# A change to a kernel

A Trainium2 kernel in raw Bass. Each change is traced through the code before it is run; then its result is given, and at the end why.

## The inputs

From the reference program:

~~~python
D_MODEL = 1024
BATCH = 1
SEQ = 256
DEPTH = 2
GRID_W = 64
CTX_LEN = 256
N_MOD = 9
D_FF = 2816
EPS = 1e-6
ROPE_BASE = 10000.0
RET_WIDTH = D_MODEL // 2
RET_HEADS = 4
RET_HEAD_DIM = RET_WIDTH // RET_HEADS
RET_CHUNK = 128
S5_WIDTH = D_MODEL - RET_WIDTH
S5_GROUP = 16
S5_GROUPS = S5_WIDTH // S5_GROUP
S5_STATE = 64
S5_DT_MIN = 0.001
S5_DT_MAX = 0.1
AB_IN_WIDTH = 4 * RET_WIDTH + S5_WIDTH
NA_HEADS = 16
NA_HEAD_DIM = D_MODEL // NA_HEADS
NA_KH_MAX = 8
NA_KW = 16
NA_QBLOCK_W = 16
NA_KSPAN_W = 2 * NA_KW
NEG_INF = -1e30
kernel_name = "hybrid_retention_s5_natten_macaron_dit"
~~~

The reference program's inputs, by name, type and shape:

~~~text
x: float32 [1, 256, 1024]
c: float32 [1, 1024]
ctx: float32 [1, 256, 1024]
c_ctx: float32 [1024]
w_mod: float32 [2, 1024, 9216]
b_mod: float32 [2, 9216]
norm_g: float32 [2, 3, 1024]
ffn_w1: float32 [2, 2, 1024, 5632]
ffn_w2: float32 [2, 2, 2816, 1024]
w_in_ab: float32 [1, 1024, 2560]
w_out_ab: float32 [1, 1024, 1024]
ret_decay_logit: float32 [1, 2, 4]
s5_lam_re: float32 [1, 2, 32, 64]
s5_lam_im: float32 [1, 2, 32, 64]
s5_log_dt: float32 [1, 2, 32]
s5_b_re: float32 [1, 2, 32, 64, 16]
s5_b_im: float32 [1, 2, 32, 64, 16]
s5_c_re: float32 [1, 2, 32, 16, 64]
s5_c_im: float32 [1, 2, 32, 16, 64]
s5_d: float32 [1, 512]
s5_glu_w: float32 [1, 512, 512]
s5_glu_b: float32 [1, 512]
na_w_qkv: float32 [1, 1024, 3072]
na_w_o: float32 [1, 1024, 1024]
na_rpb: float32 [1, 16, 15, 31]
final_g: float32 [1024]
~~~

## The kernel

This version passes the check below. Parts that the changes do not touch are left out, as marked.

~~~python
from contextlib import ExitStack
import numpy as np
import concourse.bass as bass
from concourse import mybir
F32 = mybir.dt.float32
F32R = mybir.dt.float32r
ALU = mybir.AluOpType
ACT = mybir.ActivationFunctionType
AX = mybir.AxisListType
P = 128
D = 1024
KT = D // P
NCTX = 256
NLAT = 256
T = NCTX + NLAT
# ... lines 16 to 35 left out
BASE, SIZE, ORDER = {}, {}, []
_n = 0
for _name, _count in SEGMENTS:
    BASE[_name], SIZE[_name] = _n, _count
    ORDER.append(_name)
    _n += _count
TILES = _n
MOD_BESIDE = {"ffn0.up0": (8, 2, 1, 5), "ffn0.down0": (18, 1, 0, 4), "ffn0.up1": (22, 2, 0, 5),
              "ffn1.up0": (32, 2, 1, 5), "ffn1.down0": (42, 1, 0, 4), "ffn1.up1": (46, 2, 0, 5),
              "ffn2.up0": (56, 2, 1, 5), "ffn2.down0": (66, 1, 0, 4), "ffn2.up1": (70, 2, 0, 1)}
MOD_LOADS = {}
_at = [0, 0]
for _name in ORDER:
    if _name in MOD_BESIDE:
        MOD_LOADS[_name] = tuple(_at)
# ... lines 51 to 56 stand in the diff
MAGIC = 1.5 * 2 ** 23
LN2_HI, LN2_LO = 0.693359375, -2.12194440e-4
TWO_PI = float(np.nextafter(np.float32(2 * np.pi), np.float32(0)))
# ... lines 60 to 91 left out
def weight_tiles(x):
    tiles = np.zeros((TILES, P, 2048), np.float32)
# ... lines 94 to 102 left out
    w_in = column_tiles(x["w_in_ab"][0], 256)
    put("s5_in", w_in[8:])
    put("ret_in", w_in[:8])
    put("glu", column_tiles(x["s5_glu_w"][0], 256))
    put("ab_out", column_tiles(x["w_out_ab"][0], 256))
    qkv = column_tiles(x["na_w_qkv"][0], 256)
    for n, segment in enumerate(("na_q", "na_k", "na_v")):
        put(segment, qkv[4 * n:4 * n + 4])
    put("na_out", column_tiles(x["na_w_o"][0], 256))
    return tiles
def laid_out(x):
    out = {"tiles": weight_tiles(x)}
    out["h"] = np.concatenate([x["ctx"][0], x["x"][0]]).T.reshape(KT, P, T).transpose(1, 0, 2)
    cond = np.stack([x["c_ctx"], x["c"][0]])
    out["cond"] = np.repeat(cond.reshape(1, 2 * D), P, 0)
    out["columns"] = np.concatenate(
# ... lines 119 to 124 stand in the diff
                      .reshape(KT, P, KT, 2 * P))
    def by_state(a):
        return a.reshape(2, 16, 2, 64).transpose(2, 3, 1, 0).reshape(P, 32)
    dt = np.repeat(x["s5_log_dt"][0][:, :, None], 64, 2)
    out["s5_rows"] = np.stack([by_state(a) for a in (x["s5_lam_re"][0], x["s5_lam_im"][0], dt)], 1).reshape(P, 96)
    skip = np.zeros((32, 16, 32), np.float32)
    skip[np.arange(32), :, np.arange(32)] = x["s5_d"][0].reshape(16, 32).T
    out["s5_skip"] = skip.reshape(32, 512)
    b = np.stack([x["s5_b_re"][0], x["s5_b_im"][0]]).reshape(2, 2, 16, 2, 64, 16)
    out["s5_b"] = b.transpose(3, 4, 0, 2, 1, 5).reshape(P, 1024)
    c = np.stack([x["s5_c_re"][0], x["s5_c_im"][0]]).reshape(2, 2, 16, 2, 16, 64)
    out["s5_c"] = c.transpose(3, 5, 0, 2, 1, 4).reshape(P, 1024)
    out["decay"] = np.repeat(x["ret_decay_logit"][0].reshape(1, 8), P, 0)
    p, hd, r, c = np.ogrid[0:P, 0:NH, 0:6, 0:GRID_W]
    at = hd * RELH * RELW + (5 - p // GRID_W + r) * RELW - 48 + p % GRID_W + c
    rpb = x["na_rpb"].reshape(-1)
# ... lines 141 to 146 stand in the diff
        def sbuf(name, shape, dt=F32, scope=ctx):
            return scope.enter_context(nc.sbuf_tensor(name, shape, dt))
        const = sbuf("const", [P, C_END])
# ... lines 150 to 159 left out
        w_raw = sbuf("w_raw", [P, 2, 2048])
        w_hi = sbuf("w_hi", [P, 2, 2048], F32R)
        w_lo = sbuf("w_lo", [P, 2, 2048], F32R)
# ... lines 163 to 171 left out
        sq = sbuf("sq", [P, 2, T])
        sq_acc = sbuf("sq_acc", [P, T])
        stat = sbuf("stat", [P, 2 * 2 * 2 * (P + 1)])
        scaled = sbuf("scaled", [P, 2, T])
        normed = sbuf("normed", [P, 2, T])
# ... lines 177 to 243 left out
        const_in, ident_in, columns_in, cond_in = sem("const_in"), sem("ident_in"), sem("columns_in"), sem("cond_in")
        set_done = sem("set_done")
        cond_ready = sem("cond_ready")
        w_in = [sem("w_in0"), sem("w_in1")]
        hi_ready, lo_ready = sem("hi_ready"), sem("lo_ready")
        pe_done = sem("pe_done")
        ps_free = [sem("ps_free0"), sem("ps_free1")]
        mod_in = [sem("mod_in0"), sem("mod_in1")]
        h_in = [sem(f"h_in{n}") for n in range(KT // 2)]
        start_in = [sem(f"start_in{n}") for n in range(KT)]
        start_even, start_hi, start_lo = sem("start_even"), sem("start_hi"), sem("start_lo")
        start_product, start_copied, start_turned = sem("start_product"), sem("start_copied"), sem("start_turned")
        start_gain = sem("start_gain")
        mod_summed, mod_ready = sem("mod_summed"), sem("mod_ready")
        sil_ready, g_split = sem("sil_ready"), sem("g_split")
        sq_ready, sq_summed = sem("sq_ready"), sem("sq_summed")
        total_ready, std_ready = sem("total_ready"), sem("std_ready")
        rstd_ready, rstd_spread = sem("rstd_ready"), sem("rstd_spread")
        scaled_ready, a_hi_ready = sem("scaled_ready"), sem("a_hi_ready")
        a_ready, gain_ready = sem("a_ready"), sem("gain_ready")
        half_done, h_half, sq_part, half_summed = sem("half_done"), sem("h_half"), sem("sq_part"), sem("half_summed")
        open_hi, open_lo = sem("open_hi"), sem("open_lo")
        g_hi_ready, normed_lat = sem("g_hi_ready"), sem("normed_lat")
        dve_chain = sem("dve_chain")
        final_ready = sem("final_ready")
        s5_sem = {n: sem("s5_" + n) for n in (
# ... lines 270 to 272 left out
        ret_sem = {n: sem("ret_" + n) for n in (
            "loads", "gam_in", "qk", "swapped", "rope", "gam", "exp1", "slope", "least", "cross", "exp2", "mask", "s", "p", "o",
            "osq", "kept", "gated", "sum", "std", "rstd", "spread", "mixed", "cast", "mix", "y_split", "ymix")}
        na_sem = {n: sem("na_" + n) for n in (
# ... lines 277 to 282 stand in the diff
        FFN_AT = [slice(t0, T) for t0 in FFN_T0[:3]] + [LAST_AT]
        NORM_T0 = (0, 0, 0, 0, 0, NCTX, NCTX)
        AFTER_NORM = ("ffn0.up0", "s5_in", "ffn1.up0", "ffn2.up0", "na_k", "ffn3.up0")
        def width(segment):
            if "down" in segment:
                return BLOCKS[int(segment[-1])] * P
            return 4 * 256 if segment == "glu" else 2048
        def g_base(segment):
            return 22 * int(segment[3]) + (BLOCKS[0] if segment.endswith("1") else 0)
        def segment_of(n):
            for s in ORDER:
                if BASE[s] <= n < BASE[s] + SIZE[s]:
# ... lines 295 to 326 left out
        prob = [scaled[:, 0], scaled[:, 1], normed[:, 0], normed[:, 1]]
        decay_of = [sq[:]] + [decay[:, n] for n in range(3)]
        cross_of = [prod[:, 0:512]] + [cross[:, n] for n in range(3)]
        ahead = [scaled[:, 0], scaled[:, 1], normed[:, 0], normed[:, 1]]
        hsq = [sq[:, 0], sq[:, 1], normed[:, 0], normed[:, 1]]
# ... lines 332 to 334 left out
        def early(value, n):
            return isinstance(value, int) and value < n
        def mod_at(segment, it, slot):
            first, per, begin, count = MOD_BESIDE.get(segment, (0, 0, 0, 0))
            if slot >= per or early(it, begin):
                return None
# ... lines 341 to 346 stand in the diff
            return j // 2, j % 2, 2 * (j % 2)
        def q_(name):
# ... lines 349 to 366 left out
        def mixer_loads(sp, segment):
            if segment == "ffn0.down0":
                sp.dma_start(pt[:, 0:3, :].rearrange("p a c -> p (a c)"), i["s5_rows"]).then_inc(s5_sem["rows"], 16)
                sp.dma_start(lgam, i["decay"]).then_inc(ret_sem["gam_in"], 16)
            if segment == "ret_in":
                sp.wait_ge(pe_done, BASE["s5_in"])
                sp.dma_start(lag[:], i["lags"]).then_inc(ret_sem["loads"], 16)
                sp.wait_ge(s5_sem["b"], 2)
                sp.dma_start(skip[:].rearrange("p q c -> p (q c)"), i["s5_skip"]).then_inc(s5_sem["skip"], 16)
            if segment == "ffn1.up0":
                sp.wait_ge(ret_sem["ymix"], 4)
                sp.dma_start(cond[:].rearrange("p v c -> p (v c)"), i["cond"]).then_inc(cond_in, 16)
            if segment in BIAS_BESIDE:
                sp.wait_ge(pe_done, BASE["na_k"])
                n = 8 * BIAS_BESIDE.index(segment)
                sp.dma_start(bias[:, n:n + 8].rearrange("p h r c -> p (h r c)"), i["na_bias"][:, n * 384:(n + 8) * 384]
                             ).then_inc(na_sem["bias"], 16)
        @block.sync
        def _(sp):
            def fetch_mod(segment, it, slot):
                u = mod_at(segment, it, slot)
                if u is None:
                    return
                per, begin = MOD_BESIDE[segment][1:3]
                sp.wait_ge(mod_ready, u if per == 1 or early(it, begin + 1) else u - 1)
                src = i["w_mod"][bass.ds(u, 1)].rearrange("a p c -> (a p) c")
                sp.dma_start(mod_raw[:, slot].rearrange("p a c -> p (a c)"), src).then_inc(mod_in[slot], 16)
            def fetch_weights(n, size, slot):
                if not early(n, 2):
# ... lines 396 to 404 stand in the diff
                        fetch_weights(n + 1, width(segment), 1 - slot)
# ... lines 406 to 411 stand in the diff
            sp.dma_start(columns[:], i["columns"]).then_inc(columns_in, 16)
            for n in range(KT // 2):
                sp.dma_start(h[:, 2 * n:2 * n + 2, :].rearrange("p k t -> p (k t)"),
                             i["h"][:, 2 * n:2 * n + 2, :].rearrange("p k t -> p (k t)")).then_inc(h_in[n], 16)
            sp.dma_start(const[:, C_IDENT:C_IDENT + P], i["const"][:, C_IDENT:C_IDENT + P]).then_inc(ident_in, 16)
# ... lines 417 to 422 left out
                fetch_start(m)
            sp.dma_start(const[:, P:C_END], i["const"][:, P:C_END]).then_inc(const_in, 16)
# ... lines 425 to 430 stand in the diff
                    sp.wait_ge(mod_ready, FIRST_UNITS)
                if segment == "ffn0.down1":
# ... lines 433 to 440 stand in the diff
            for k in range(KT):
                sp.wait_ge(final_ready, k + 1)
                sp.dma_start(out[k], out_t[:, k, :]).then_inc(out_stored, 16)
# ... lines 444 to 454 stand in the diff
                def finish(it, slot):
                    act.wait_ge(pe_done, BASE[segment] + 2 * it + slot + 1)
                    nc.scalar.activation(sil[:, slot, t0:T], ps[slot][:, 0, t0:T], ACT.Silu).then_inc(sil_ready, 1)
                    act.wait_ge(ps_free[slot], BASE[segment] // 2 + it + 1)
                    g = g_hi[:, bass.ds(2 * it + slot, 1), FFN_AT[int(segment[3])]].rearrange("p a t -> p (a t)")
                    nc.scalar.activation(g, gated[:, slot, t0:T], ACT.Copy).then_inc(g_hi_ready, 1)
                def body(it, last):
                    for slot in range(2):
# ... lines 463 to 468 stand in the diff
                    finish(0, 1)
# ... lines 470 to 476 stand in the diff
                t0 = NORM_T0[k_norm]
                per = 1 if "down" in last_h_tile(k_norm) else 2
# ... lines 479 to 484 left out
                nc.scalar.activation(sq[:, slot, t0:T], h[:, bass.ds(k, 1), t0:T].rearrange("p a t -> p (a t)"),
                                     ACT.Square).then_inc(sq_ready, 1)
            def down(segment):
                nxt = segment_of(BASE[segment] + SIZE[segment])
                k_norm = NORM_BESIDE.get(segment)
                tiles = SIZE[segment]
                def step(t, slot, first=False):
                    if segment == "ab_out" and t == 0:
                        pass
                    elif not (isinstance(t, int) and t == tiles - 1):
                        split_hi(BASE[segment] + t + 1, width(segment), 1 - slot)
                    elif nxt:
                        split_hi(BASE[segment] + t + 1, width(nxt), 0)
                    if k_norm and not first:
                        if "down" in segment:
                            square(k_norm, t - 1, 1 - slot)
                        else:
# ... lines 502 to 517 stand in the diff
                        prepare(0)
                else:
                    for t in range(tiles):
                        step(t, t % 2, t == 0)
            def halved_norm(k_norm):
                n = BASE[AFTER_NORM[k_norm]]
                last = range(norm_first(k_norm), KT)
                def square_half(k, half):
# ... lines 526 to 531 left out
                    ins = nc.scalar.activation(sq[:, k % 2, b:e], h[:, k, b:e], ACT.Square)
# ... lines 533 to 542 left out
                nc.scalar.activation(warm[:], eps[:], ACT.Sqrt)
                for k in last:
                    square_half(k, 0)
                root(0)
                for k in range(3):
                    high(k, 0)
                act.wait_ge(w_in[1], 8 * (n + 2))
                act.wait_ge(pe_done, n)
                nc.scalar.activation(w_hi[:, 1, 0:1024], w_raw[:, 1, 0:1024], ACT.Copy).then_inc(open_hi, 1)
                for k in last:
                    square_half(k, 1)
                high(3, 0)
                nc.scalar.activation(w_hi[:, 1, 1024:2048], w_raw[:, 1, 1024:2048], ACT.Copy).then_inc(hi_ready, 1)
# ... lines 556 to 577 left out
            def begin():
                def start_rows(m):
# ... lines 580 to 582 left out
                    nc.scalar.activation(start_row[:, m % 2, :], bank[m % 2][:, 0:2 * P], ACT.Copy).then_inc(start_copied, 1)
# ... lines 584 to 588 left out
                for n in range(KT // 2):
# ... lines 590 to 592 left out
                    nc.scalar.activation(scaled[:, n % 2, :], h[:, 2 * n, :], ACT.Square).then_inc(start_even, 1)
# ... lines 594 to 596 left out
                act.wait_ge(w_in[0], 16)
                nc.scalar.activation(w_hi[:, 0, 0:512], w_raw[:, 0, 0:512], ACT.Copy).then_inc(start_hi, 1)
                nc.scalar.activation(w_hi[:, 0, 512:2048], w_raw[:, 0, 512:2048], ACT.Copy).then_inc(hi_ready, 1)
# ... lines 600 to 627 left out
                    nc.scalar.activation(lg[2], lg[1], ACT.Ln, bias=ones[:, 0:1]).then_inc(ret_sem["exp1"], 1)
            def mixer0():
                S, R = s5_sem, ret_sem
# ... lines 631 to 638 stand in the diff
                            ins = nc.scalar.activation(
                                us[32 * s:32 * s + 32, 8 * j + q:8 * j + q + 5:4, :],
                                ps[j][32 * q:32 * q + 32, :, s::4], ACT.Copy)
                    ins.then_inc(S["us_act"], 1)
                def evacuate(j):
                    n = base + j
                    act.wait_ge(pe_done, n + 1)
                    p = ps[j % 2]
                    if j < 4:
                        nc.scalar.activation(qk[:, 2 * j:2 * j + 2, :], p[:, :, :], ACT.Copy).then_inc(R["qk"], 1)
                    elif j < 6:
                        nc.scalar.activation(vtok[:, :, (j - 4) * 256:(j - 3) * 256],
                                             p.rearrange("p a (b c) -> p (a b) c", b=2), ACT.Copy).then_inc(ps_free[j % 2], 1)
# ... lines 652 to 688 left out
                def turned(pair):
                    act.wait_ge(S["turned"], pair + 1)
                    nc.scalar.activation(vt[:, pair % 2].rearrange("p a b -> p (a b)"), bank[1 + pair % 2][:],
                                         ACT.Copy).then_inc(S["vt"], 1)
                def kernel_rows(pair):
# ... lines 694 to 697 left out
                    for s in range(4):
                        at = 224 * ql + 32 * (3 - s)
                        ins = nc.scalar.activation(kt[32 * s:32 * s + 32, b % 2, ql, :], ps_sum[0:32, at:at + P], ACT.Copy)
# ... lines 701 to 706 left out
                                                   bank[0][32 * t:32 * t + 32, q * P:(q + 1) * P], ACT.Gelu_apprx_tanh)
                    ins.then_inc(S["gelu"], 1)
                angles(0)
# ... lines 710 to 716 stand in the diff
                turned(1)
                def slopes(hd):
                    act.wait_ge(R["loads"], 16)
                    act.wait_ge(R["gam"], 2)
                    act.wait_ge(S["v" if hd == 0 else "y"], 16)
                    nc.scalar.activation(decay_of[hd][:, 0, :], lag[:], ACT.Copy, scale=lg[4][:, 4 + hd:5 + hd]).then_inc(R["slope"], 1)
# ... lines 723 to 728 left out
                def keep(hd):
                    act.wait_ge(R["o"], hd + 1)
                    nc.scalar.activation(hsq[hd], ps_sum[:], ACT.Square).then_inc(R["osq"], 1)
                    nc.scalar.activation(heads[:, hd, :], ps_sum[:], ACT.Copy).then_inc(R["kept"], 1)
                def sigmoids(j):
                    act.wait_ge(pe_done, BASE["glu"] + j + 1)
# ... lines 735 to 738 left out
                for b in range(8):
                    if b:
# ... lines 741 to 747 stand in the diff
                        turned(2 * b + 2)
                        turned(2 * b + 3)
# ... lines 750 to 780 left out
                for hd in range(4):
                    act.wait_ge(R["mixed"], hd + 1)
                    nc.scalar.activation(a_hi[:, 4 + hd, :], heads[:, hd, :], ACT.Copy).then_inc(R["cast"], 1)
                down("ab_out")
            def mixer1():
                N = na_sem
                norm(4)
                for segment in ("na_k", "na_q", "na_v"):
                    for j in range(4):
# ... lines 790 to 792 left out
                        act.wait_ge(pe_done, n + 1)
# ... lines 794 to 815 left out
                def copy_turned(j):
# ... lines 817 to 820 left out
                    nc.scalar.activation(prob_t[:, at:at + 2, :], ps[1][:, :, :], ACT.Copy).then_inc(N["copied"], 1)
                def high(tile):
                    act.wait_ge(N["o"], 4 * tile + 4)
                    nc.scalar.activation(
                        a_hi[:, tile, LAST_AT].rearrange("p (r c) -> p r c", c=GRID_W),
                        bank[tile % 2][:, 0:NLAT].rearrange("p (r c) -> p r c", c=GRID_W)[:, :, ::-1],
                        ACT.Copy).then_inc(N["hi"], 1)
# ... lines 828 to 849 left out
        def _(dve):
            chain = [0]
            def link(ins):
# ... lines 853 to 862 stand in the diff
                    c, v = n // 2, n % 2
                    if between and n == 2:
# ... lines 865 to 870 left out
                at = bass.ds(2 * u, 2)
# ... lines 872 to 882 left out
            def up(segment):
                t0 = FFN_T0[int(segment[3])]
                opens = segment in AFTER_NORM
# ... lines 886 to 889 left out
                def low(j, slot):
                    dve.wait_ge(g_hi_ready, g_base(segment) + j + 1)
                    hi, lo = [x[:, bass.ds(j, 1), FFN_AT[int(segment[3])]].rearrange("p a t -> p (a t)") for x in (g_hi, g_lo)]
                    nc.vector.tensor_tensor(lo, gated[:, slot, t0:T], hi.bitcast(F32), ALU.subtract).then_inc(g_split, 1)
                def body(it, last):
                    for slot in range(2):
                        nxt = width(segment) if not (last and slot) else width(segment_of(BASE[segment] + SIZE[segment]))
                        def between():
                            if not early(2 * it + slot, 1):
                                low(2 * it + slot - 1, 1 - slot)
# ... lines 900 to 905 stand in the diff
                    low(0, 0)
                    gating(0, 1)
                else:
# ... lines 909 to 915 stand in the diff
            def residual(n, slot, at, pair, t0, gated_by=gate):
                dve.wait_ge(pe_done, n + 1)
                for m in range(pair):
                    for half, b, e in halves(t0):
                        ins = nc.vector.scalar_tensor_tensor(
                            h[:, bass.ds(at + m, 1), b:e].rearrange("p a t -> p (a t)"),
                            ps[slot][:, m, b:e], gated_by[:, half, bass.ds(at + m, 1)],
                            h[:, bass.ds(at + m, 1), b:e].rearrange("p a t -> p (a t)"), ALU.mult, ALU.add)
                ins.then_inc(ps_free[slot], 1)
            def down(segment):
# ... lines 926 to 932 left out
                nxt = segment_of(BASE[segment] + SIZE[segment])
                def body(it, last):
                    for slot in range(2):
                        n = BASE[segment] + 2 * it + slot
                        def between():
                            if not (last and slot):
                                split_lo(n + 1, width(segment), 1 - slot)
                            elif nxt:
                                split_lo(n + 1, width(nxt), 1 - slot)
                        mod_beside(segment, it, slot, between)
                        if segment == "ffn0.down1" and 2 * it + slot < KT - 1:
                            prepare(2 * it + slot + 1)
                        if segment == "ffn0.down0" and last and slot:
# ... lines 946 to 951 stand in the diff
                else:
                    with dve.Fori(0, SIZE[segment] // 2 - 1) as it:
                        body(it, False)
                body(SIZE[segment] // 2 - 1, True)
            def halved_norm(k_norm):
# ... lines 957 to 965 left out
                def root_mean_half(half):
# ... lines 967 to 970 left out
                    parts = bank[half][:, 0:12].rearrange("p (n t) -> p t n", t=4)
# ... lines 972 to 975 left out
                def scale(k, half):
                    b, e = HALVES[half][1:]
                    if k >= 4:
                        dve.wait_ge(a_ready, made(k_norm, k - 4, half))
                    nc.vector.scalar_tensor_tensor(ahead[k % 4][:, b:e], h[:, k, b:e], gain[:, half, k:k + 1],
                                                   bank[half][:, b:e], ALU.mult, ALU.mult).then_inc(scaled_ready, 1)
                def low(k, half):
                    b, e = HALVES[half][1:]
                    dve.wait_ge(a_hi_ready, made(k_norm, k, half))
                    nc.vector.scalar_tensor_tensor(a_lo[:, k, b:e], ahead[k % 4][:, b:e],
                                                   modv[:, col(k_norm, 0) + k, half:half + 1],
                                                   a_hi[:, k, b:e].bitcast(F32), ALU.add, ALU.subtract).then_inc(a_ready, 1)
# ... lines 988 to 1002 left out
                dve.wait_ge(pe_done, n)
# ... lines 1004 to 1007 left out
                nc.vector.tensor_tensor(w_lo[:, 1, 0:1024], w_raw[:, 1, 0:1024], w_hi[:, 1, 0:1024].bitcast(F32),
                                        ALU.subtract).then_inc(open_lo, 1)
                low(3, 0)
                root_mean_half(1)
                dve.wait_ge(hi_ready, n + 2)
                nc.vector.tensor_tensor(w_lo[:, 1, 1024:2048], w_raw[:, 1, 1024:2048], w_hi[:, 1, 1024:2048].bitcast(F32),
                                        ALU.subtract).then_inc(lo_ready, 1)
# ... lines 1015 to 1021 left out
            def norm(k_norm):
# ... lines 1023 to 1034 left out
                def scale(k):
                    if k >= 4:
                        dve.wait_ge(a_ready, KT * PART_BASE[k_norm] + k - 3)
# ... lines 1038 to 1044 left out
                for k in range(KT):
                    dve.wait_ge(a_hi_ready, KT * PART_BASE[k_norm] + k + 1)
                    nc.vector.scalar_tensor_tensor(a_lo[:, k, LAST_AT], ahead[k % 4][:, NCTX:T],
                                                   modv[:, col(k_norm, 0) + k, 1:2],
                                                   a_hi[:, k, LAST_AT].bitcast(F32), ALU.add, ALU.subtract).then_inc(a_ready, 1)
# ... lines 1050 to 1053 left out
            def begin():
                def scale(k):
                    nc.vector.tensor_tensor(scaled[:, k % 2, :], h[:, k, :], ps_sum[:], ALU.mult).then_inc(scaled_ready, 1)
                for n in range(KT // 2):
# ... lines 1058 to 1062 left out
                    nc.vector.tensor_tensor(sq[:, n % 2, :], scaled[:, n % 2, :], normed[:, n % 2, :], ALU.add).then_inc(sq_ready, 2)
                root_mean(0)
                dve.wait_ge(start_hi, 1)
                nc.vector.tensor_tensor(w_lo[:, 0, 0:512], w_raw[:, 0, 0:512], w_hi[:, 0, 0:512].bitcast(F32),
                                        ALU.subtract).then_inc(start_lo, 1)
# ... lines 1068 to 1071 left out
                for k in range(KT):
# ... lines 1073 to 1084 left out
                    nc.vector.tensor_tensor(a_lo[:, k, :], normed[:, k % 2, :], a_hi[:, k, :].bitcast(F32),
                                            ALU.subtract).then_inc(a_ready, 1)
                    if k < KT - 2:
                        scale(k + 2)
                    if k == 0:
                        dve.wait_ge(hi_ready, 1)
                        nc.vector.tensor_tensor(w_lo[:, 0, 512:2048], w_raw[:, 0, 512:2048], w_hi[:, 0, 512:2048].bitcast(F32),
                                                ALU.subtract).then_inc(lo_ready, 1)
                    if k == 1:
                        split_lo(1, 2048, 1)
            def root_mean(k_norm):
                t0 = NORM_T0[k_norm]
                dve.wait_ge(sq_summed, KT * (k_norm + 1))
                parts = ps_sum[:, 0:4 * (3 if k_norm else KT // 2)].rearrange("p (n t) -> p t n", t=4)
                nc.vector.tensor_reduce(total[:, t0 // P:], parts[:, t0 // P:], AX.X, ALU.add).then_inc(total_ready, 1)
# ... lines 1100 to 1214 left out
            def mixer0():
                S, R = s5_sem, ret_sem
                mul, add, sub = ALU.mult, ALU.add, ALU.subtract
                base = BASE["ret_in"]
                norm(1)
                for j in range(2):
                    dve.wait_ge(pe_done, BASE["s5_in"] + j + 1)
# ... lines 1222 to 1229 stand in the diff
                    ins.then_inc(ps_free[j], 1)
                def build_w(b):
# ... lines 1232 to 1299 left out
                        nc.vector.tensor_tensor(x, x, p, add).then_inc(R["rope"] if m == 0 else ps_free[j % 2], 1)
                dve.wait_ge(S["pads"], 1)
# ... lines 1302 to 1315 stand in the diff
                        fraction(b + 1)
                        build_c(b + 1)
# ... lines 1318 to 1345 left out
                def y_mix(j):
                    dve.wait_ge(ps_free[j], (BASE["glu"] + j) // 2 + 1)
# ... lines 1348 to 1354 left out
                dve.wait_ge(pe_done, BASE["glu"])
# ... lines 1356 to 1378 left out
                dve.wait_ge(pe_done, BASE["glu"] + 2)
# ... lines 1380 to 1404 left out
            def mixer1():
# ... lines 1406 to 1426 left out
                def scale_probs(j):
# ... lines 1428 to 1431 left out
                    for n in range(2):
                        nc.vector.tensor_scalar(prob[at + n], prob[at + n], recip[:, 2 * j + n:2 * j + n + 1], None,
                                                ALU.mult).then_inc(N["scaled"], 1)
                def low(tile):
                    dve.wait_ge(N["hi"], tile + 1)
                    nc.vector.tensor_tensor(
# ... lines 1438 to 1440 left out
                        ALU.subtract).then_inc(N["mix"], 1)
# ... lines 1442 to 1474 left out
        def _(pool):
            def add_squares(k_norm):
                t0 = NORM_T0[k_norm]
                pool.wait_ge(sq_summed, KT * k_norm)
                for k in range(1, KT - 2):
# ... lines 1480 to 1482 left out
                    nc.gpsimd.tensor_tensor(sq_acc[:, t0:T], sq[:, 0, t0:T] if k == 1 else sq_acc[:, t0:T],
                                            sq[:, k % 2, t0:T], ALU.add).then_inc(sq_summed, 2 if k == 1 else 1)
            def mixer0():
# ... lines 1486 to 1490 left out
                pool.wait_ge(pe_done, BASE["s5_in"])
# ... lines 1492 to 1507 left out
        def _(pe):
# ... lines 1509 to 1516 left out
            def up(segment):
                t0 = FFN_T0[int(segment[3])]
                def body(it):
                    for slot in range(2):
                        pe.wait_ge(lo_ready, BASE[segment] + 2 * it + slot + 1)
                        pe.wait_ge(ps_free[slot], BASE[segment] // 2 + it)
                        w = [x[:, slot].rearrange("p (k h f) -> p k h f", k=KT, h=2) for x in (w_hi, w_lo)]
                        for k in range(KT):
                            for m in range(2):
                                mm = three(ps[slot][:, m, t0:T], [x[:, k, m] for x in w],
                                           (a_hi[:, k, FFN_AT[int(segment[3])]], a_lo[:, k, FFN_AT[int(segment[3])]]),
                                           k == 0, k == KT - 1)
                        mm.then_inc(pe_done, 1)
                opens = segment in AFTER_NORM
# ... lines 1531 to 1536 left out
            def down(segment):
# ... lines 1538 to 1540 left out
                def tile(it, slot):
                    pe.wait_ge(lo_ready, BASE[segment] + 2 * it + slot + 1)
# ... lines 1543 to 1550 left out
                    mm.then_inc(pe_done, 1)
                its = SIZE[segment] // 2
# ... lines 1553 to 1560 left out
            def close(k_norm, K, pair, weights, rows):
# ... lines 1562 to 1569 left out
                pe.wait_ge(lo_ready, n + 1)
# ... lines 1571 to 1586 left out
                if first == KT - 1:
                    half_sums(sq[:, 0], 1, 1).then_inc(sq_summed, 1)
                part(range(5, 6), 1)
                spread_half(k_norm, 0)
                part(range(6, K), 1).then_inc(pe_done, 1)
# ... lines 1592 to 1602 left out
            def halved_opening(k_norm):
                n = BASE[AFTER_NORM[k_norm]]
                def unit(slot, k, b, e, half):
# ... lines 1606 to 1608 left out
                    for m in range(2):
                        lo = (lambda: pe.wait_ge(a_ready, made(k_norm, k, half))) if slot == 0 and m == 0 else None
                        mm = three(ps[slot][:, m, b:e], [x[:, k, m] for x in w], (a_hi[:, k, b:e], a_lo[:, k, b:e]),
                                   k == 0 and half == 0, k == KT - 1, lo)
                    if k == KT - 1:
                        mm.then_inc(pe_done, 1)
                pe.wait_ge(lo_ready, n + 1)
# ... lines 1616 to 1619 left out
                for k in range(norm_first(k_norm), KT):
                    half_sums(sq[:, k % 2], k - KT + 3, 1).then_inc(sq_summed, 1)
# ... lines 1622 to 1631 left out
                for slot, k in ((0, 4), (0, 5), (0, 6), (0, 7), (1, 4), (1, 5), (1, 6), (1, 7)):
                    if (slot, k) == (1, 4):
                        pe.wait_ge(lo_ready, n + 2)
                    unit(slot, k, 0, T, 1)
            def norm(k_norm):
# ... lines 1637 to 1639 left out
                for k in (KT - 2, KT - 1):
                    pe.wait_ge(sq_ready, KT * k_norm + k + 1)
                    sums(sq[:, k % 2], k - KT + 3, t0).then_inc(sq_summed, 1)
# ... lines 1643 to 1647 left out
            def begin():
# ... lines 1649 to 1664 left out
                def first_products(slot, k):
                    if slot == 0:
                        if k == 0:
                            pe.wait_ge(start_lo, 1)
                        if k == 2:
                            pe.wait_ge(lo_ready, 1)
                        pe.wait_ge(a_hi_ready, k + 1)
                    elif k == 0:
                        pe.wait_ge(lo_ready, 2)
# ... lines 1674 to 1677 left out
                    if slot == 0:
                        pe.wait_ge(a_ready, k + 1)
                    for m in range(2):
                        mm = pe.matmul(ps[slot][:, m, :], w[0][:, k, m], a_lo[:, k, :], start=False, stop=(k == KT - 1))
                    if k == KT - 1:
                        mm.then_inc(pe_done, 1)
                pe.wait_ge(set_done, 6)
                pe.wait_ge(cond_ready, 1)
                for n in range(KT // 2):
                    pe.wait_ge(sq_ready, 2 * n + 2)
                    sums(sq[:, n % 2], n, 0).then_inc(sq_summed, 2)
# ... lines 1689 to 1710 left out
            def opening(k_norm):
# ... lines 1712 to 1715 left out
                for slot, k in order:
                    if k == 0:
                        pe.wait_ge(lo_ready, n + slot + 1)
# ... lines 1719 to 1722 left out
                    w = [x[:, slot].rearrange("p (k h f) -> p k h f", k=KT, h=2) for x in (w_hi, w_lo)]
                    for m in range(2):
                        lo = (lambda: pe.wait_ge(a_ready, KT * PART_BASE[k_norm] + k + 1)) if slot == 0 and m == 0 else None
                        mm = three(ps[slot][:, m, t0:T], [x[:, k, m] for x in w],
                                   (a_hi[:, k, LAST_AT], a_lo[:, k, LAST_AT]), k == 0, k == KT - 1, lo)
                    if k == KT - 1:
                        mm.then_inc(pe_done, 1)
            def mixer0():
# ... lines 1731 to 1733 left out
                    return x.rearrange("p n c -> p (n c)")
                def in_scan_order(x, d):
                    return x.rearrange("p (b j) -> p b j", b=2)[:, :, ::-1] if d else x
# ... lines 1737 to 1743 stand in the diff
                        for t in ((0, 1, 2), (3,))[part]:
                            o = ps[slot][:, t // 2, (t % 2) * 256:(t % 2) * 256 + 256]
# ... lines 1746 to 1748 left out
                    else:
                        w = [x[:, slot].rearrange("p (k m f) -> p k m f", k=KT, m=2) for x in (w_hi, w_lo)]
# ... lines 1751 to 1754 left out
                    if part == 1:
                        mm.then_inc(pe_done, 1)
# ... lines 1757 to 1851 left out
                def glu_tile(j):
                    n = BASE["glu"] + j
                    pe.wait_ge(lo_ready, n + 1)
# ... lines 1855 to 1859 left out
                    mm.then_inc(pe_done, 1)
                def out_tile(j, ks):
                    n = BASE["ab_out"] + j
                    pe.wait_ge(lo_ready, n + 1)
# ... lines 1864 to 1873 left out
                    if k == 3:
                        mm.then_inc(pe_done, 1)
                for b in range(8):
# ... lines 1877 to 1887 left out
                    else:
                        for n in (6, 7):
                            pe.wait_ge(ps_free[n % 2], (BASE["ret_in"] + n) // 2 + 1)
# ... lines 1891 to 1913 left out
                pe.wait_ge(ps_free[1], (BASE["glu"] + 1) // 2 + 1)
# ... lines 1915 to 1927 left out
            def pair_tile_from(segment, j):
                n, slot = BASE[segment] + j, j % 2
                pe.wait_ge(lo_ready, n + 1)
# ... lines 1931 to 1936 left out
                mm.then_inc(pe_done, 1)
            def pair_tile(segment, j, K, at, before=None, t0=0, rows=None):
                n, slot = BASE[segment] + j, j % 2
                pe.wait_ge(lo_ready, n + 1)
# ... lines 1941 to 1949 left out
                mm.then_inc(pe_done, 1)
            def value_tile(segment, j):
                n, slot = BASE[segment] + j, j % 2
                pe.wait_ge(lo_ready, n + 1)
# ... lines 1954 to 1960 left out
                mm.then_inc(pe_done, 1)
            def mixer1():
# ... lines 1963 to 1980 left out
                def turn_probs(j):
# ... lines 1982 to 1984 left out
                    for n in range(2):
                        pe.wait_ge(N["scaled"], 2 * j + n + 1)
# ... lines 1987 to 2042 left out
~~~

## The check

Each version is built for the chip and then run in the instruction-level simulator with its race detector on. The run must end, and the outputs must be finite and agree with the reference within bounds. A version can fail by a data race, a semaphore race, a deadlock, NaN or inf, wrong values, a read of memory that it has not written, or a refusal by the build. The simulator fills memory that was never written with NaN and refuses most reads of bytes that still belong to an earlier tile. The race detector takes semaphore waits and drains, with what follows from them, as order. Queue order serves between TensorE's matmuls and transposes, except in the row-tile case below; on another engine it does not order a compute instruction's write after an earlier compute instruction's read, whatever the distance. It also counts as data races, when nothing orders them, two engines on one PSUM bank and 32-partition quadrant, reads included; two matmuls from different row tiles of one tiling mode into one bank and quadrant; and two Pool instructions in which different Q7 cores both read or both write the same 16 partitions, the cores being counted from each operand's start partition. A wait on an engine's compute instruction covers its earlier compute instructions. Most reads of SBUF or PSUM bytes last written under another tensor's name are refused, padding included.

## Change 1, to the kernel above

~~~diff
--- before.py
+++ after.py
@@ -51,6 +51,7 @@
         for _slot in range(MOD_BESIDE[_name][1]):
             _at[_slot] += MOD_BESIDE[_name][3]
 BIAS_BESIDE = ("na_q", "na_v")
+PIECES = 16
 C_BIAS, C_GAIN, C_GLU, C_COND = 0, 2 * CHUNKS, 2 * CHUNKS + 56, 2 * CHUNKS + 60
 C_PICK = C_COND + 2 * KT
 COLUMNS = C_PICK + 2
@@ -119,6 +120,8 @@
         [by_partition(x["b_mod"]), by_partition(x["norm_g"]), by_partition(x["final_g"]), by_partition(x["s5_glu_b"]),
          cond.reshape(2, KT, P).transpose(2, 1, 0).reshape(P, 2 * KT),
          (np.arange(P)[:, None] % 32 == np.arange(2)).astype(np.float32)], 1)
+    out["split"] = (out["tiles"][BASE["ret_in"]:BASE["ret_in"] + 8].reshape(8, P, 2, 1024).transpose(0, 2, 1, 3)
+                    .reshape(PIECES, P, 1024))
     out["w_mod"] = (x["w_mod"].transpose(0, 2, 1).reshape(UNITS_MOD, 2, P, D).transpose(0, 2, 1, 3)
                     .reshape(UNITS_MOD, P, 2 * D))
     out["w_start"] = (x["w_mod"][0][:, 0:2 * D].reshape(KT, P, 2, KT, P).transpose(3, 1, 0, 2, 4)
@@ -141,6 +144,7 @@
     out["na_bias"] = rpb[np.clip(at, 0, rpb.size - 1)].reshape(P, NH * 6 * GRID_W)
     return {n: np.ascontiguousarray(a) for n, a in out.items()}
 def program(nc, i, out):
+    parts = nc.dram_tensor("parts", (PIECES, 2, P, 1024), F32, kind="Internal").ap()
     with ExitStack() as ctx:
         def sem(name):
             return ctx.enter_context(nc.semaphore(name))
@@ -277,6 +281,8 @@
             "bias", "masked", "s", "added", "max", "exp", "recip", "scaled", "turned", "copied", "o",
             "hi", "mix")}
         out_stored = sem("out_stored")
+        piece_in, piece_hi, piece_lo, piece_stored = sem("piece_in"), sem("piece_hi"), sem("piece_lo"), sem("piece_stored")
+        parts_in = [sem("parts_in0"), sem("parts_in1")]
         NORM_OF = (0, 2, 3, 5)
         FFN_T0 = (0, 0, 0, NCTX)
         LAST_AT = slice(112, 112 + NLAT)
@@ -341,6 +347,15 @@
             if begin + count < SIZE[segment] // 2 and not early(it, begin + count):
                 return None
             return first + per * (it - begin) + slot if begin else first + per * it + slot
+        def piece_at(segment, it, slot):
+            if segment == "ffn0.up0" and not early(it, 1):
+                return 2 * it + slot - 2
+            if segment == "ffn0.down0" and not (isinstance(it, int) and it == 3):
+                return 2 * it + slot + 10
+            return None
+        piece_raw = scaled[:].rearrange("p s t -> p (s t)")
+        piece_high = normed[:].rearrange("p s t -> p (s t)").bitcast(F32R)
+        piece_low = sq[:].rearrange("p s t -> p (s t)").bitcast(F32R)
         score_bank = [ps_all[:, 0:2, :], banks[:, 2:4, :]]
         PAIRS = UNITS // 2
         def pair_of(j):
@@ -396,9 +411,37 @@
                     sp.wait_ge(lo_ready, n - 1)
                 src = i["tiles"][bass.ds(n, 1), :, 0:size].rearrange("a p c -> (a p) c")
                 sp.dma_start(w_raw[:, slot, 0:size], src).then_inc(w_in[slot], 16)
+            def store_piece(p):
+                sp.wait_ge(piece_hi, p + 1)
+                sp.dma_start(parts[bass.ds(p, 1), 0].rearrange("a p c -> (a p) c"), piece_high.bitcast(F32)).then_inc(piece_stored, 16)
+                sp.wait_ge(piece_lo, p + 1)
+                sp.dma_start(parts[bass.ds(p, 1), 1].rearrange("a p c -> (a p) c"), piece_low.bitcast(F32)).then_inc(piece_stored, 16)
+            def load_piece(p):
+                if early(p, 1):
+                    sp.wait_ge(a_ready, KT)
+                src = i["split"][bass.ds(p, 1)].rearrange("a p c -> (a p) c")
+                sp.dma_start(piece_raw, src).then_inc(piece_in, 16)
+            def fetch_parts(j):
+                sp.wait_ge(pe_done, BASE["ret_in"] + j - 1)
+                sp.dma_start(w_hi[:, j % 2].bitcast(F32).rearrange("p (a c) -> p a c", a=2),
+                             parts[2 * j:2 * j + 2, 0].rearrange("a p c -> p a c")).then_inc(parts_in[j % 2], 16)
+                sp.dma_start(w_lo[:, j % 2].bitcast(F32).rearrange("p (a c) -> p a c", a=2),
+                             parts[2 * j:2 * j + 2, 1].rearrange("a p c -> p a c")).then_inc(w_in[j % 2], 16)
+            def retention_input():
+                for j in range(2):
+                    sp.wait_ge(lo_ready, BASE["ret_in"] - 1 + j)
+                    sp.dma_start(w_raw[:, j, 0:width("glu")], i["tiles"][BASE["glu"] + j, :, 0:width("glu")]).then_inc(w_in[j], 16)
+                for j in range(1, 8):
+                    fetch_parts(j)
             def body(segment, it, last):
                 for slot in range(2):
                     n = BASE[segment] + 2 * it + slot
+                    if segment == "s5_in" and slot == 1:
+                        sp.wait_ge(piece_stored, 32 * PIECES)
+                        fetch_parts(0)
+                        continue
+                    if segment == "glu" and slot == 0:
+                        continue
                     if early(n, 1):
                         pass
                     elif not (last and slot):
@@ -406,6 +449,13 @@
                     elif segment_of(BASE[segment] + SIZE[segment]):
                         fetch_weights(n + 1, width(segment_of(BASE[segment] + SIZE[segment])), 0)
                     fetch_mod(segment, it, slot)
+                    p = piece_at(segment, it, slot)
+                    if p is not None:
+                        if not early(p, 1):
+                            store_piece(p - 1)
+                        load_piece(p)
+                    elif segment == "ffn0.down0" and slot == 0:
+                        store_piece(PIECES - 1)
             def fetch_start(m):
                 sp.dma_start(start_w[:, m].rearrange("p k c -> p (k c)"), i["w_start"][m].rearrange("p k c -> p (k c)")
                              ).then_inc(start_in[m], 16)
@@ -425,6 +475,9 @@
             sp.dma_start(cond[:].rearrange("p v c -> p (v c)"), i["cond"]).then_inc(cond_in, 16)
             for segment in ORDER:
                 mixer_loads(sp, segment)
+                if segment == "ret_in":
+                    retention_input()
+                    continue
                 its = SIZE[segment] // 2
                 body(segment, 0, its == 1)
                 if segment == "ffn0.up0":
@@ -433,8 +486,10 @@
                     sp.wait_ge(mod_ready, 32)
                     sp.dma_start(b_raw[:].rearrange("p n c k -> p (n c k)"), i["s5_b"]).then_inc(s5_sem["loads"], 16)
                     sp.dma_start(c_in[:].rearrange("p n c k -> p (n c k)"), i["s5_c"]).then_inc(s5_sem["loads"], 16)
+                if segment == "ffn0.up0":
+                    body(segment, 1, False)
                 if its > 2:
-                    with sp.Fori(1, its - 1) as it:
+                    with sp.Fori(2 if segment == "ffn0.up0" else 1, its - 1) as it:
                         body(segment, it, False)
                 if its > 1:
                     body(segment, its - 1, True)
@@ -444,11 +499,19 @@
             sp.wait_ge(out_stored, 16 * KT)
         @block.scalar
         def _(act):
-            def split_hi(n, size, slot):
+            def split_hi(n, size, slot, count=1):
                 act.wait_ge(w_in[slot], 8 * (n + 2 - slot))
                 if not early(n, 2):
                     act.wait_ge(pe_done, n - 1)
-                nc.scalar.activation(w_hi[:, slot, 0:size], w_raw[:, slot, 0:size], ACT.Copy).then_inc(hi_ready, 1)
+                nc.scalar.activation(w_hi[:, slot, 0:size], w_raw[:, slot, 0:size], ACT.Copy).then_inc(hi_ready, count)
+            def piece_to_high(p):
+                if p is not None:
+                    act.wait_ge(piece_in, 16 * (p + 1))
+                    if early(p, 1):
+                        act.wait_ge(a_ready, KT)
+                    else:
+                        act.wait_ge(piece_stored, 32 * p)
+                    nc.scalar.activation(piece_high, piece_raw, ACT.Copy).then_inc(piece_hi, 1)
             def up(segment):
                 t0 = FFN_T0[int(segment[3])]
                 opens = segment in AFTER_NORM
@@ -463,6 +526,7 @@
                         nxt = width(segment) if not (last and slot) else width(segment_of(BASE[segment] + SIZE[segment]))
                         split_hi(BASE[segment] + 2 * it + slot + 1, nxt, 1 - slot)
                         finish(it, slot)
+                        piece_to_high(piece_at(segment, it, slot))
                 if opens:
                     split_hi(BASE[segment] + 2, width(segment), 0)
                     finish(0, 0)
@@ -470,7 +534,9 @@
                     if segment in ("ffn0.up0", "ffn1.up0"):
                         act.wait_ge(cond_in, 16 if segment == "ffn0.up0" else 32)
                         nc.scalar.activation(cond[:], cond[:], ACT.Silu).then_inc(cond_ready, 1)
-                with act.Fori(1 if opens else 0, SIZE[segment] // 2 - 1) as it:
+                if segment == "ffn0.up0":
+                    body(1, False)
+                with act.Fori(2 if segment == "ffn0.up0" else 1 if opens else 0, SIZE[segment] // 2 - 1) as it:
                     body(it, False)
                 body(SIZE[segment] // 2 - 1, True)
             def square(k_norm, k, slot):
@@ -502,16 +568,19 @@
                             for m in range(2):
                                 square(k_norm, 2 * t - 2 + m, m)
                 if segment == "ffn0.down1":
+                    act.wait_ge(piece_stored, 32 * PIECES)
                     for t in range(tiles):
                         step(t, t % 2, t == 0)
                         if t < tiles - 1:
                             prepare(t + 1)
                 elif "down" in segment:
-                    step(0, 0, True)
-                    step(1, 1)
+                    for slot in range(2):
+                        step(slot, slot, slot == 0)
+                        piece_to_high(piece_at(segment, 0, slot))
                     with act.Fori(1, tiles // 2 - 1) as it:
                         for slot in range(2):
                             step(2 * it + slot, slot)
+                            piece_to_high(piece_at(segment, it, slot))
                     step(tiles - 2, 0)
                     step(tiles - 1, 1)
                     if segment == "ffn0.down0":
@@ -631,8 +700,6 @@
                 base = BASE["ret_in"]
                 norm(1)
                 for j in range(2):
-                    if j == 0:
-                        split_hi(BASE["ret_in"], 2048, 0)
                     act.wait_ge(pe_done, BASE["s5_in"] + j + 1)
                     for q in range(0, 2):
                         for s in range(4):
@@ -710,7 +777,6 @@
                 present_outputs(0)
                 scan_rates(0)
                 scan_rates(1)
-                split_hi(base + 1, 2048, 1)
                 sines(0)
                 evacuate(0)
                 turned(0)
@@ -741,7 +807,8 @@
                         gelu(2 * b - 1)
                     kernel_rows(2 * b)
                     kernel_rows(2 * b + 1)
-                    split_hi(base + b + 2, 2048 if b < 6 else width("glu"), b % 2)
+                    if b >= 6:
+                        split_hi(base + b + 2, width("glu"), b % 2, 9 if b == 6 else 1)
                     if b < 7:
                         angles(b + 1)
                         present_outputs(b + 1)
@@ -853,10 +920,16 @@
                 chain[0] += 1
                 ins.then_inc(dve_chain, 1)
                 dve.wait_ge(dve_chain, chain[0])
-            def split_lo(n, size, slot):
+            def split_lo(n, size, slot, count=1):
                 dve.wait_ge(hi_ready, n + 1)
                 nc.vector.tensor_tensor(w_lo[:, slot, 0:size], w_raw[:, slot, 0:size],
-                                        w_hi[:, slot, 0:size].bitcast(F32), ALU.subtract).then_inc(lo_ready, 1)
+                                        w_hi[:, slot, 0:size].bitcast(F32), ALU.subtract).then_inc(lo_ready, count)
+            def piece_to_low(p):
+                if p is not None:
+                    dve.wait_ge(piece_hi, p + 1)
+                    if not early(p, 1):
+                        dve.wait_ge(piece_stored, 32 * p)
+                    nc.vector.tensor_tensor(piece_low, piece_raw, piece_high.bitcast(F32), ALU.subtract).then_inc(piece_lo, 1)
             def mod_unit(u, raw, junk, acc, between=None):
                 done = 4 * (u - FIRST_UNITS)
                 for n in range(4):
@@ -900,6 +973,7 @@
                             split_lo(BASE[segment] + 2 * it + slot + 1, nxt, 1 - slot)
                         mod_beside(segment, it, slot, between)
                         gating(it, slot)
+                        piece_to_low(piece_at(segment, it, slot))
                 if opens:
                     split_lo(BASE[segment] + 2, width(segment), 0)
                     gating(0, 0)
@@ -909,7 +983,9 @@
                     body(0, False)
                 if segment in ("ffn0.up0", "ffn1.up0"):
                     dve.wait_ge(cond_ready, 2 if segment == "ffn0.up0" else 3)
-                with dve.Fori(1, SIZE[segment] // 2 - 1) as it:
+                if segment == "ffn0.up0":
+                    body(1, False)
+                with dve.Fori(2 if segment == "ffn0.up0" else 1, SIZE[segment] // 2 - 1) as it:
                     body(it, False)
                 body(SIZE[segment] // 2 - 1, True)
                 low(SIZE[segment] - 1, 1)
@@ -946,6 +1022,7 @@
                             prepare(0)
                         if not (last and slot and closing(segment)):
                             residual(n, slot, 2 * it + slot, 1, FFN_T0[f])
+                        piece_to_low(piece_at(segment, it, slot))
                 if segment == "ffn0.down1":
                     for it in range(SIZE[segment] // 2 - 1):
                         body(it, False)
@@ -1222,8 +1299,6 @@
                     for q in range(2, 4):
                         for s in range(4):
                             if q == 3 and s == 3:
-                                if j == 0:
-                                    split_lo(BASE["ret_in"], 2048, 0)
                                 dve.wait_ge(S["us_act"], j + 1)
                             ins = nc.vector.tensor_copy(us[32 * s:32 * s + 32, 8 * j + q:8 * j + q + 5:4, :],
                                                         ps[j][32 * q:32 * q + 32, :, s::4])
@@ -1302,14 +1377,13 @@
                 build_w(0)
                 fraction(0)
                 build_c(0)
-                split_lo(base + 1, 2048, 1)
                 for b in range(8):
                     rotate(2 * b)
                     turn_back(2 * b)
                     if b < 7:
                         build_w(b + 1)
-                    if b < 7:
-                        split_lo(base + b + 2, 2048 if b < 6 else width("glu"), b % 2)
+                    if b == 6:
+                        split_lo(base + 8, width("glu"), 0, 9)
                     rotate(2 * b + 1)
                     turn_back(2 * b + 1)
                     if b < 7:
@@ -1737,7 +1811,8 @@
                 def input_tile(j, part):
                     n, slot = BASE["ret_in"] + j, j % 2
                     if part == 0:
-                        pe.wait_ge(lo_ready, n + 1)
+                        pe.wait_ge(parts_in[slot], 16 * (j // 2 + 1))
+                        pe.wait_ge(w_in[slot], 8 * (n + 2 - slot))
                         pe.wait_ge(ps_free[slot], n // 2)
                     if j in (4, 5):
                         w = [x[:, slot].rearrange("p (k f) -> p k f", k=KT) for x in (w_hi, w_lo)]
~~~

### Trace

1. Hunks in order.
   - `PIECES = 16` is a new constant.
   - `out["split"]` is a new input: the eight ret_in tiles cut into 16 halves of [128, 1024].
   - `parts` is an internal DRAM tensor (16, 2, 128, 1024).
   - New semaphores: `piece_in`, `piece_hi`, `piece_lo`, `piece_stored`, and `parts_in[0..1]`.
   - `piece_at` maps iterations to pieces. `piece_raw`, `piece_high` and `piece_low` are views of `scaled`, `normed` and `sq`.
   - SP: `store_piece`, `load_piece`, `fetch_parts` and `retention_input`. `body` gets two `continue` paths, ret_in leaves the ordinary loop, and up0 trip 1 is unrolled.
   - ACT: `split_hi` gets a count and `piece_to_high` is added. The ret_in splits go; those at b >= 6 stay, the first with count 9.
   - DVE: the same for `split_lo`, plus `piece_to_low`.
   - PE: `input_tile` waits `parts_in[slot]` and `w_in[slot]` in place of `lo_ready`.

2. Piece numbers. The mod table and `2 * it + slot + 10` suggest up0 has 12 tiles: its 1..5 give pieces 0..9. down0 has 8 tiles: its 0..2 give 10..15, and it 3 gives None. The total is 16. Each view is 2*512 = 1024 fp32 per partition, the size of one piece. These agree.

3. Does the piece pipeline order its buffers?
   - Piece 0: `load_piece` and `piece_to_high` wait `a_ready` >= 8, which follows the last DVE read of `scaled` and `normed` in `begin`. ACT also waits `piece_in` >= 16, and DVE waits `piece_hi` >= 1.
   - Piece 1: SP runs `store_piece(0)`, waiting `piece_hi` 1 and then `piece_lo` 1, before it overwrites `piece_raw`. ACT and DVE wait `piece_stored` >= 32 before overwriting `normed` and `sq`.
   - Piece 9: the wait is 288, which is nine pieces times two stores. Store 9 cannot start before ACT's wait, because it needs `piece_hi` 10. The threshold therefore has one meaning.
   - Piece 15 is stored at down0 it 3, slot 0, by `store_piece(PIECES - 1)`.
   - ACT waits 512 before down1, ahead of the squares that write `sq`. That closes on the printed lines; the hidden uses inside `prepare` cannot be seen.

4. Can SP block the kernel by waiting on `piece_lo`? At it 1, slot 1, SP first issues `fetch_weights(n + 1, ...)` and only then waits for piece 0's low half. DVE makes that half at the end of it 1, slot 0, and needs only weights fetched earlier. There is no cycle.

5. Who writes `parts` before it is read? In s5_in slot 1, `sp.wait_ge(piece_stored, 32 * PIECES)` demands all 32 completions, 512 in all, before `fetch_parts(0)`. DRAM order is closed there, for later parts too, since they come from the same queue after the wait.

6. Buffer reuse of `w_hi` and `w_lo`. Taking up0 12, up1 10, two downs of 8 and s5_in 2, ret_in starts at 40. `fetch_parts(0)` waits pe_done >= 39, so tile 38, the previous user of slot 0, is finished. `fetch_parts(1)` waits 40, so tile 39 is finished; `fetch_parts(2)` waits 41, so tile 40 is finished. Write-after-read is held for every j.

7. The two glu loads into `w_raw`. j = 0 waits lo_ready >= 39 and j = 1 waits >= 40. The last readers of `w_raw[:, 0]` and `w_raw[:, 1]` are then done. `hi_ready` and `lo_ready` stand at 40 and jump by 9 at tile 48, which matches the nine tiles 40..48. SP's glu body skips slot 0 and fetches ab_out tile 0 in slot 1, after lo_ready >= 49. These counts close.

8. `w_in` by increments. Before ret_in, slot 0 has 20 loads (tiles 0, 2, ..., 38), so `w_in[0]` = 320, and slot 1 likewise has 320. The order of increments that SP then issues is:
   - `fetch_parts(0)`: low part 0, `w_in[0]` +16;
   - `retention_input`: glu 0 on `w_in[0]` +16, and glu 1 on `w_in[1]` +16;
   - `fetch_parts(1)` on `w_in[1]`, `fetch_parts(2)` on `w_in[0]`, and so on.

   PE waits `8 * (n + 2 - slot)`: tile 40 needs `w_in[0]` >= 336, tile 41 needs `w_in[1]` >= 336, and tile 42 needs `w_in[0]` >= 352.

9. Does 336 on slot 0 mean that low part 0 has landed? Between `fetch_parts(0)` and the glu 0 load stands only `sp.wait_ge(lo_ready, BASE["ret_in"] - 1 + j)` with value 39. That says nothing of low part 0, so both DMAs can be in flight on `w_in[0]`. Glu 0's 16 increments, or a mixture of both, reach 336. The Trainium skill's DMA page states exactly this: two DMAs in flight on one semaphore let a wait pass before the first has fully landed, and one queue does not order completions.

10. Does another wait rescue it? `parts_in[slot]` is incremented by the `w_hi` DMA alone, which is separate from the `w_lo` DMA. It does not cover `w_lo`. `ps_free` concerns PSUM only. Nothing printed in `input_tile` waits for the low part by any other semaphore.

11. Tile 41 is worse. `w_in[1]` reaches 336 through glu 1, issued before `fetch_parts(1)`. The wait for low part 1 is already satisfiable without it, and PE may read `w_lo[:, 1]` while the DMA still writes. Tile 42 needs 352, which low part 0 and glu 0 give together, so low part 2 is not awaited either. The middle tiles are all one load short: tile 46 needs 384 from 320, four increments, and low parts 0, 2, 4 with glu 0 are already four. At tile 48, `split_hi` waits 400, five increments, which is right.

12. Remaining places. The fp32 bitcasts at the SBUF ends of these DMAs avoid a casting DMA on SP, and the source and destination shapes [128, 2, 1024] agree. The new high and low operands are SBUF views on ACT and DVE with equal start partitions. No build refusal is visible.

13. Weighing. The root fault is that the glu loads share `w_in` with the low parts and are issued ahead of parts 1..7, beside part 0. Two reports follow from it: a wait that different increments can meet (first at tile 40's `w_in[0]` >= 336), and an unordered read of `w_lo` against its DMA. The ambiguous wait stands before the matmuls that read, exists on every schedule, and is met earliest, so a semaphore race is the likelier first report. A data race on `w_lo` is the nearest alternative. The forecast is failure by semaphore race.

Verdict before the run: it fails with a semaphore race (chance of passing: 5 in 100).

### Result

The version failed with a semaphore race.

~~~text
SemaphoreRace: PE (I-7664) waits for semaphore $106 w_in0 >= 336, which can be met by SP (I-392) (incremented it to 336) and also by SP (I-398) (incremented it to 352): on hardware the wait may pass after either.
~~~

## Trying a fix

Steps 8, 9 and 11 found this fault: tile 40's PE wait `w_in0 >= 336` can pass on I-392 or I-398, low part 0 or glu tile 0, both in flight. Tiles 41 to 47 count one load short. A repair needs each glu load landed before its slot's first part, and thresholds counting both.

~~~diff
--- before.py
+++ after.py
@@ -428,8 +428,10 @@
                 sp.dma_start(w_lo[:, j % 2].bitcast(F32).rearrange("p (a c) -> p a c", a=2),
                              parts[2 * j:2 * j + 2, 1].rearrange("a p c -> p a c")).then_inc(w_in[j % 2], 16)
+            def load_glu(j):
+                sp.wait_ge(lo_ready, BASE["ret_in"] - 1 + j)
+                sp.dma_start(w_raw[:, j, 0:width("glu")], i["tiles"][BASE["glu"] + j, :, 0:width("glu")]).then_inc(w_in[j], 16)
+                sp.wait_ge(w_in[j], 8 * (BASE["ret_in"] + 2))
             def retention_input():
-                for j in range(2):
-                    sp.wait_ge(lo_ready, BASE["ret_in"] - 1 + j)
-                    sp.dma_start(w_raw[:, j, 0:width("glu")], i["tiles"][BASE["glu"] + j, :, 0:width("glu")]).then_inc(w_in[j], 16)
+                load_glu(1)
                 for j in range(1, 8):
                     fetch_parts(j)
@@ -439,4 +441,5 @@
                     if segment == "s5_in" and slot == 1:
                         sp.wait_ge(piece_stored, 32 * PIECES)
+                        load_glu(0)
                         fetch_parts(0)
                         continue
@@ -1813,5 +1816,5 @@
                     if part == 0:
                         pe.wait_ge(parts_in[slot], 16 * (j // 2 + 1))
-                        pe.wait_ge(w_in[slot], 8 * (n + 2 - slot))
+                        pe.wait_ge(w_in[slot], 8 * (n + 4 - slot))
                         pe.wait_ge(ps_free[slot], n // 2)
                     if j in (4, 5):
~~~

Each slot goes from 320 to 336 by its glu load, which SP awaits before the first part. Parts then give 352, 368, 384 and 400, which are PE's new thresholds, and each later part follows the PE tile two before it. The splits of tiles 48 and 49 still wait for 400. The new SP waits need only splits that precede ret_in, so no cycle appears. The main risk is a second fault in left-out uses of `sq`, `scaled` or `normed`. Chance of passing: 66 in 100.

The patched version passed the check.

The run confirms that no printed or left-out line needed a further repair under this check; the patched version was not run on a chip. The patch cures the fault: each `load_glu(j)` lands before its slot's first part is issued. It gives up the overlap of each glu load with that part, since SP waits in between. The three hunks passed together, so none is proven alone. The words "A repair needs" above are too strict: by the code, low parts counted on `parts_in` together with the high parts, and so apart from the glu loads, would also serve if the thresholds of the PE and of every ACT wait on `w_in` from the glu splits on were set to match. The printed code shows no other place to mend.

## Why change 1 failed

The deciding rule, from the Trainium skill's DMA page, is that where two DMAs in flight share a semaphore, a wait that counts only the earlier one can pass before that one has fully landed, since the later one's increments can fill the count. A wait that counts both in full is sound, as `piece_stored` shows. An increment that a wait did not count is safe when it is ordered after the wait or after the counted increments.

A chip would be harmed: PE could multiply with `w_lo` bytes not yet landed (not run). The kernel before the change orders this through `lo_ready`: PE waits `n + 1`, and SP waits `n - 1` before refilling a slot.

The trace in hindsight. The forecast was right, and steps 8 and 9 decided it. Step 9 is false in "stands only `sp.wait_ge(lo_ready": `mixer_loads` for ret_in also runs there, with `sp.wait_ge(pe_done, BASE["s5_in"])`, `sp.wait_ge(s5_sem["b"], 2)` and two DMAs. Neither wait covers low part 0, so the conclusion stands. Step 1 is false in "DVE: the same": ACT keeps b 6 and 7, DVE only `if b == 6:`. Step 2's sizes rested on left-out `SEGMENTS`; the message's threshold confirms the base of 40. Step 3 left `prepare` open; the patched version's run found no race there.

To carry over. When a change puts a second DMA stream on a semaphore that a consumer counts, list the increments in issue order. Check that each threshold counts every earlier increment, and that each increment it does not count comes after the wait or after the counted DMAs have landed.
